# A change to a kernel

A Trainium2 kernel in Tile. Each change is traced through the code before it is run; then its result is given, and at the end why.

## The inputs

From the reference program:

~~~python
D_MODEL = 1024
BATCH = 1
SEQ = 2048
DEPTH = 1
CHUNK = 64
N_MIXERS = 2
CONV_WIDTH = 3
N_HEADS = 16
HEAD_DIM = D_MODEL // N_HEADS
LEFT_CHUNKS = 8
BAND = (LEFT_CHUNKS + 1) * CHUNK
MAX_REL_DIST = 256
N_REL = 2 * MAX_REL_DIST + 1
D_FF = (((8 * D_MODEL + 2) // 3 + 255) // 256) * 256
N_CONV_LAYERS = (DEPTH + N_MIXERS - 1) // N_MIXERS
N_ATTN_LAYERS = DEPTH // N_MIXERS
N_ADA = 6
RMS_EPS = 1e-6
NEG_INF = -1e30
kernel_name = "hybrid_conv_chunkattn_sandwich_adaln"
_drawn_inputs = setup_inputs
def setup_inputs(seed: int = 0) -> dict:
    key = jax.random.key(seed)
    ks = jax.random.split(key, 14)
    f32 = jnp.float32
    sd = D_MODEL ** -0.5
    x = jax.random.normal(ks[0], (BATCH, SEQ, D_MODEL), f32)
    c = jax.random.normal(ks[1], (BATCH, D_MODEL), f32)
    ada_w = jax.random.normal(ks[2], (DEPTH, D_MODEL, N_ADA * D_MODEL), f32) * (0.5 * sd)
    ada_b = jax.random.normal(ks[3], (DEPTH, N_ADA * D_MODEL), f32) * 0.02
    norm_gains = 1.0 + 0.02 * jax.random.normal(ks[4], (DEPTH, 4, D_MODEL), f32)
    conv_w_in = jax.random.normal(ks[5], (N_CONV_LAYERS, D_MODEL, 3 * D_MODEL), f32) * sd
    conv_w = jax.random.normal(ks[6], (N_CONV_LAYERS, CONV_WIDTH, D_MODEL), f32) * (CONV_WIDTH ** -0.5)
    conv_w_out = jax.random.normal(ks[7], (N_CONV_LAYERS, D_MODEL, D_MODEL), f32) * sd
    attn_w_qkv = jax.random.normal(ks[8], (N_ATTN_LAYERS, D_MODEL, 3 * D_MODEL), f32) * sd
    attn_rel_bias = jax.random.normal(ks[9], (N_ATTN_LAYERS, N_HEADS, N_REL), f32) * 0.1
    attn_w_out = jax.random.normal(ks[10], (N_ATTN_LAYERS, D_MODEL, D_MODEL), f32) * sd
    ffn_w_gate_up = jax.random.normal(ks[11], (DEPTH, D_MODEL, 2 * D_FF), f32) * sd
    ffn_w_down = jax.random.normal(ks[12], (DEPTH, D_FF, D_MODEL), f32) * (D_FF ** -0.5)
    return {"x": x, "c": c, "ada_w": ada_w, "ada_b": ada_b, "norm_gains": norm_gains,
            "conv_w_in": conv_w_in, "conv_w": conv_w, "conv_w_out": conv_w_out,
            "attn_w_qkv": attn_w_qkv, "attn_rel_bias": attn_rel_bias, "attn_w_out": attn_w_out,
            "ffn_w_gate_up": ffn_w_gate_up, "ffn_w_down": ffn_w_down}
def setup_inputs(seed=0):
    import zlib
    import numpy as np
    out = dict(_drawn_inputs(seed))
    spreads = {}
    factors = {'norm_gains': 3.769}
    for name, (base, spread) in spreads.items():
        noise = np.random.default_rng([zlib.crc32(name.encode()), seed]).standard_normal(out[name].shape)
        drawn = base * np.exp(spread * noise) if base else spread * noise
        out[name] = __import__('jax').numpy.asarray(drawn.astype(out[name].dtype))
    for name, factor in factors.items():
        out[name] = (out[name] * factor).astype(out[name].dtype)
    return out
~~~

## The kernel

This version passes the check below. Parts that the changes do not touch are left out, as marked.

~~~python
from contextlib import ExitStack
from functools import partial
import numpy as np
import concourse.bass as bass
import concourse.tile as tile
from concourse import mybir
from concourse._compat import with_exitstack
F32 = mybir.dt.float32
F32R = mybir.dt.float32r
AF = mybir.ActivationFunctionType
ALU = mybir.AluOpType
P = 128
D = 1024
T = 2048
FF = 2816
KD = D // P
NF = FF // P
FH = NF // 2
EPS = 1e-6
CH = 512
NU = 2
KQ = FH // 2
QW = KQ * 2 * P
PARTS = ((0, 512), (512, 1024), (1024, QW))
LEAD = 3
UNSPLIT = {"P5": "c"}
EARLY = 5
# ... lines 28 to 34 stand in the diff
LEAD_TURN = ("P1", "P2", "P7", "P6", "P5", "P3", "P4")
STEP_TURN = ("P1", "P2", "P6", "P5", "P3", "P7", "P4")
INNER_TURN = ("P1", "P7", "P6", "P4", "P5", "P2", "P3")
EARLY_TURN = ("P1", "P2", "P6", "P7", "P5", "P4", "P3")
FIRST_OF = {"P1": "11", "P7": "22", "P6": "21", "P3": "12"}
SECOND_OF = {"P2": "11", "P5": "22", "P4": "21"}
LAST_OF = {"P2": "11", "P5": "22", "P4": "21", "P3": "12"}
PLAIN = {"P2": 0, "P3": 0, "P7": 1, "P4": 1}
RAW_BLOCK = {"P1": 0, "P2": 3, "P3": 2}
@with_exitstack
def hybrid_conv_layer(
    ctx: ExitStack,
    tc: tile.TileContext,
    x: bass.AP,
    xt_d: bass.AP,
    vec: bass.AP,
    eye: bass.AP,
    ada1: bass.AP,
    ada: bass.AP,
    c_row: bass.AP,
    w_in: bass.AP,
    w_out: bass.AP,
    w_gu: bass.AP,
    w_down: bass.AP,
    w_rest: bass.AP,
    out: bass.AP,
):
    nc = tc.nc
    class Engine:
        def __init__(self, engine):
            self.engine = engine
        def __getattr__(self, op):
            f = getattr(self.engine, op)
            def emit(*args, **kwargs):
                return tc.keep_in_program_order(f(*args, **kwargs))
            return emit
    V, A, PE, G, SP = map(Engine, (nc.vector, nc.scalar, nc.tensor, nc.gpsimd, nc.sync))
    const = ctx.enter_context(tc.tile_pool(name="const", bufs=1))
    bigs, pairs, raws, sb = (ctx.enter_context(tc.tile_pool(name=n, bufs=1)) for n in ("bigs", "pairs", "raws", "sb"))
    dram = ctx.enter_context(tc.tile_pool(name="dram", bufs=1, space=bass.MemoryType.DRAM))
    ps = ctx.enter_context(tc.tile_pool(name="ps", bufs=1, space=bass.MemoryType.PSUM))
    def big(name, dt=F32):
        return bigs.tile([P, 4, CH], dt, tag="big", bufs=NBIG, name=name)
    def raw(name):
        return raws.tile([P, CH], F32, tag="raw", bufs=NRAW, name=name)
    def pair(name):
        return pairs.tile([P, 2, CH], F32, tag="wp", bufs=NWP, name=name)
    def tmp(name):
        return sb.tile([P, CH + 2], F32, tag="tmp", bufs=NTMP, name=name)
    def small(n, name):
        return sb.tile([P, n], F32, tag="small", bufs=16, name=name)
    def bank(name):
        return ps.tile([P, CH], F32, tag="mm", bufs=8, name=name)
    now = [0]
    waiting = []
    def later(slots, f):
        waiting.append((now[0] + slots, len(waiting), f))
    def run(gen):
        def step():
            n = next(gen, None)
            if n is not None:
                later(n, step)
        step()
    def due():
        while True:
            ready = [w for w in waiting if w[0] <= now[0]]
            if not ready:
                return
            for w in sorted(ready, key=lambda w: w[:2]):
                waiting.remove(w)
                w[2]()
    def spare_bank():
        s = slots[min(int(now[0]), len(slots) - 1)]
        return s.ph.kind in ("in", "gu") or s.op not in ("P1", "P2")
    vt = const.tile([P, 112 + 24], F32, name="vt")[:, :112]
    A.dma_start(vt, vec)
    ident = const.tile([P, P], F32, name="ident")
    c_half = [tmp(f"c1_{h}")[:, :CH] for h in range(2)]
    for h in range(2):
        A.dma_start(c_half[h], c_row[:, h * CH : (h + 1) * CH].to_broadcast((P, CH)))
# ... lines 115 to 134 left out
    def mods_later(ms, pace):
        s2 = {(m, h): sb.tile([P, KD], F32, tag="ms", bufs=4, name=f"ms{m}_{h}") for m in ms for h in range(2)}
        for h in range(2):
# ... lines 138 to 148 left out
            yield pace
            load(1)
            yield pace
            A.activation(row, row, AF.Silu)
            load(2)
            yield pace
            for i, (m, n) in enumerate(todo):
# ... lines 156 to 158 left out
                yield pace
# ... lines 160 to 174 left out
    def root(v, name):
        q = sb.tile([P, 4], F32, tag="q", bufs=8, name=name + "q")
        G.tensor_tensor(q, v, mhalf, ALU.pow)
# ... lines 178 to 196 left out
    def spread_later(q, name, put, lag=4):
        dg = diagonal(q, name)
        yield lag
        put(spread(dg, name))
    def keep_row(q, name):
        row = scratch([CH], name + "w")
        later(8, lambda: A.dma_start(row.rearrange("(p t) -> p t", t=4), q))
# ... lines 204 to 234 left out
        v = small(4, name + "v")
        V.tensor_tensor(v, s[0], s[1], ALU.add)
        V.tensor_scalar(v, v, EPS, None, ALU.add)
        yield 1
        q = yield from root(v, name)
        yield 1
        yield from spread_later(q, name, put, 6)
    def scratch(shape, name):
        return dram.tile(shape, F32, name=name)
    ops = ("A11", "A12", "A22", "S1", "S2", "S3", "S4")
    y_d = [{o: scratch([P, 4, CH], f"y{u}{o}") for o in ops} for u in range(NU)]
    act_d = [{o: scratch([P, FH, CH], f"act{u}{o}") for o in ops} for u in range(NU)]
    z_d = [[scratch([P, KD, CH], f"z{u}{c}") for c in range(2)] for u in range(NU)]
    x1_d = [[scratch([P, KD, CH], f"x1{u}{c}") for c in range(2)] for u in range(NU)]
    inner_d = {o: {i: scratch([P, KQ, CH], f"f{o}{i}") for i in ("S1", "S2", "S3", "S4")} for o in ops}
    weights = {"in": w_in, "out": w_out, "gu": w_gu, "down": w_down}
    kept = {}
    def width(kind, grp):
        return CH
    def load_block(kind, grp, b):
        n = width(kind, grp)
        t = raw(f"{kind}{grp}b{b}")
        SP.dma_start(t[:, :n], weights[kind][grp, b][:, :n])
        return t[:, :n]
    class Blocks:
        NEEDS = {"P1": ("11",), "P2": ("21",), "P7": ("12", "22"), "P6": ("12", "22", "11+")}
        AFTER = {"P5": ("P2", "P6")}
        FROM = {"11": 0, "12": 1, "22": 2, "21": 3, "11+": 0}
        def __init__(self, kind, grp):
            self.kind, self.grp, self.b, self.split, self.summed = kind, grp, {}, {}, set()
        def load(self, op):
            for i in self.NEEDS.get(op, ()):
                if i not in self.b:
                    self.b[i] = load_block(self.kind, self.grp, self.FROM[i])
        def sum(self, op):
            b = self.b
            if op in ("P7", "P6") and "T3" not in self.summed:
                self.summed.add("T3")
                V.tensor_tensor(b["12"], b["22"], b["12"], ALU.subtract)
            if op == "P6":
                V.tensor_tensor(b["11+"], b["12"], b["11+"], ALU.add)
            if op == "P5":
                V.tensor_tensor(b["21"], b["21"], b["11+"], ALU.subtract)
                V.tensor_tensor(b["11+"], b["22"], b["11+"], ALU.subtract)
        def operand(self, op):
            return self.b[{"P1": "11", "P2": "21", "P3": "22", "P4": "21", "P5": "11+", "P6": "11+", "P7": "12"}[op]]
    class Between(Blocks):
        TURN = ("P1", "P3", "P5", "P2", "P7", "P6", "P4")
        NEEDS = {"P1": ("11",), "P3": ("22",), "P5": ("12",), "P2": ("21",)}
        AFTER = {"P5": ("P1",), "P6": ("P5",), "P4": ("P2",)}
        def sum(self, op):
            b = self.b
            if op == "P5":
                V.tensor_tensor(b["11"], b["12"], b["11"], ALU.subtract)
            elif op == "P7":
                V.tensor_tensor(b["12"], b["22"], b["12"], ALU.subtract)
            elif op == "P6":
                V.tensor_tensor(b["11"], b["22"], b["11"], ALU.subtract)
            elif op == "P4":
                V.tensor_tensor(b["21"], b["21"], b["11"], ALU.subtract)
        def operand(self, op):
            return self.b[{"P1": "11", "P3": "22", "P5": "11", "P2": "21", "P7": "12", "P6": "11", "P4": "21"}[op]]
    class Single:
        AFTER = {}
        def __init__(self, kind, grp, cols):
            self.kind, self.grp, self.cols = kind, grp, cols
        def load(self, op):
            self.t = raw(f"{self.kind}{self.grp}{op}")[:, : self.cols.stop - self.cols.start]
            if op in ("P1", "P2", "P3"):
                src = weights[self.kind][self.grp, {"P1": 0, "P2": 3, "P3": 2}[op]]
            else:
                src = kept[self.kind, self.grp, op]
            SP.dma_start(self.t, src[:, self.cols])
        def sum(self, op):
            pass
        def operand(self, op):
            return self.t
    def block_sums(pace, E, load, n, store):
        b11, b12 = load(0), load(1)
        yield pace
# ... lines 315 to 331 stand in the diff
            for op in ("P5", "P7", "P6", "P4"):
                kept[kind, grp, op] = scratch([P, CH], f"k{kind}{grp}{op}")
            store = lambda op, t, grp=grp: A.dma_start(kept[kind, grp, op], t)
            yield from block_sums(pace, G, partial(load_block, kind, grp), CH, store)
    outer_w = {op: [w_down[b, v] for v in range(4)] + [w_rest[b]] for op, b in RAW_BLOCK.items()}
    inner_w, rest_w = {}, {}
    def from_hbm(src, name):
        t = raw(name)
        SP.dma_start(t[:, : src.shape[-1]], src)
        return t
    def outer_sums(pace, E):
        for op in ("P5", "P7", "P6", "P4"):
            outer_w[op] = [scratch([P, QW], f"kdown{op}{v}") for v in range(4)] + [scratch([P, CH], f"kdown{op}r")]
        for v in range(5):
            for c0, c1 in PARTS if v < 4 else ((0, CH),):
                part = lambda t, c0=c0, c1=c1: t[:, c0:c1]
                src = [w_down[b, v] if v < 4 else w_rest[b] for b in range(4)]
                load = lambda b, src=src, part=part, v=v: from_hbm(part(src[b]), f"down{v}b{b}")
                store = lambda op, t, part=part, v=v, n=c1 - c0: A.dma_start(part(outer_w[op][v]), t[:, :n])
                yield from block_sums(pace, E, load, c1 - c0, store)
    def inner_sums(op, c0, c1, pace, E):
        src = outer_w[op]
        load = lambda v: from_hbm(src[v][:, c0:c1], f"downq{op}{v}")
        store = lambda o, t: A.dma_start(inner_w[op, o][:, c0:c1], t[:, : c1 - c0])
        yield from block_sums(pace, E, load, c1 - c0, store)
# ... lines 357 to 365 stand in the diff
            inner_w[op, o] = scratch([P, QW], f"qdown{op}{o}")
# ... lines 367 to 373 stand in the diff
            return t
        def store(i, t):
            A.dma_start(inner_d[o][i][:, m, :], t)
        x21, x22 = load(1, m), load(1, KQ + m)
        yield pace
# ... lines 379 to 395 stand in the diff
            self.op, self.i, self.part, self.split = op, i, part, {}
            self.n = 4 * P if part < 2 or i in PLAIN else 2 * P
        def load(self, _):
            op, i = self.op, self.i
            c0, c1 = PARTS[self.part]
            src = outer_w[op][RAW_BLOCK[i]] if i in RAW_BLOCK else inner_w[op, i]
            self.t = raw(f"down{op}{i}")
            SP.dma_start(self.t[:, : c1 - c0], src[:, c0:c1])
            if self.n > c1 - c0:
                rest = rest_w[op] if i == "P4" else outer_w[op][4][:, : 2 * P] if i == "P2" else outer_w[op][4][:, 2 * P :]
                SP.dma_start(self.t[:, c1 - c0 : self.n], rest)
        def sum(self, op):
            pass
        def operand(self, op):
            return self.t[:, : self.n]
    class Weight:
        def __init__(self, kind, grp, op, of, keep=False, ks=None, whole_words=False):
            self.whole_words = whole_words
            self.kind, self.grp, self.op, self.of, self.keep = kind, grp, op, of, keep
            self.key = (kind, grp, op)
            self.n = of.n if kind == "down" else CH
            if ks:
                self.n = len(ks) * P
                self.of = Single(kind, grp, slice(ks[0] * P, (ks[-1] + 1) * P))
            elif of:
                of.split[op] = self
        def whole(self):
            if self.of is None:
                self.w = pair(f"{self.kind}{self.grp}{self.op}k")
                SP.dma_start(self.w[:, :, : self.n], kept[self.key][:, :, : self.n])
        def blocks(self):
            if self.of:
                self.of.load(self.op)
        def sums(self):
            if self.of:
                for op in self.of.AFTER.get(self.op, ()):
                    advance("low", self.of.split[op].place)
                self.of.sum(self.op)
        def high(self):
            if self.of:
                self.t = self.of.operand(self.op)
                if self.whole_words:
                    return
                self.w = pair(f"{self.kind}{self.grp}{self.op}")
                A.copy(self.w[:, 0, : self.n].bitcast(F32R), self.t)
        def low(self):
            if self.of and not self.whole_words:
                w, n = self.w, self.n
                V.tensor_tensor(w[:, 1, :n].bitcast(F32R), self.t, w[:, 0, :n], ALU.subtract)
                if self.keep:
                    kept[self.key] = scratch([P, 2, CH], f"k{self.kind}{self.grp}{self.op}")
                    E, lag = (SP, 1) if self.kind == "gu" else (A, 2)
                    later(lag, lambda: E.dma_start(kept[self.key][:, :, :n], w[:, :, :n]))
    class Phase:
        def __init__(self, kind, u):
            self.kind, self.u, self.name = kind, u, f"{kind}{u}"
            self.A = {}
            if kind == "in":
                turn = ((0,), (1,), (2,), (3,)) if u == 0 else ((1,), (0, 2), (3,))
                self.groups = [(f, j) for js in turn for f in "cCb" for j in js]
            elif kind == "gu":
                self.groups = [("g", f + FH * i) for f in range(FH) for i in range(2)]
            else:
                self.groups = [("z", i) for i in range(4)]
            self.state = [Group(self, n, *g) for n, g in enumerate(self.groups)] if kind != "down" else []
    class Slot:
        def __init__(self, ph, n, op, sub=0):
            self.ph, self.n, self.op, self.sub = ph, n, op, sub
            self.g = ph.state[n]
            self.key, self.ks, subs = 0, range(4), 1
            if ph.kind == "out" and op in ("P1", "P2"):
                self.ks, subs = (range(3), range(3, 4))[sub], 2
            self.first, self.last = sub == 0, sub == subs - 1
            if ph.kind == "in":
                self.grp = 3 * self.g.i + "cCb".index(self.g.what)
            else:
                self.grp = n
    class Step:
        def __init__(self, ph, op, i, part):
            self.ph, self.op, self.i, self.part, self.n = ph, op, i, part, -1
            units = [(k, g) for k in range(KQ) for g in range(2)][4 * part : 4 * part + 4]
            if part == 2 and i in PLAIN:
                units += [(KQ, g) for g in range(2)]
            self.units = units
    def resident(ph):
        early = EARLY if ph.name == "in0" else LEAD
        s = [Slot(ph, n, op) for op in LEAD_TURN for n in range(early if op in ("P1", "P2") else LEAD)]
        for n in range(LEAD, len(ph.groups)):
# ... lines 484 to 487 left out
            s += [Slot(ph, n, "P6"), Slot(ph, n, "P7")]
            if n > LEAD:
                s.append(Slot(ph, n - 1, "P4"))
            s.append(Slot(ph, n, "P5"))
        return s + [Slot(ph, n, "P3"), Slot(ph, n, "P4")]
# ... lines 493 to 498 left out
    class Group:
# ... lines 500 to 519 left out
        def after(self, op):
# ... lines 521 to 526 left out
            elif op == "P6":
                self.c21 = self.dst("21")
                A.copy(self.c21, self.pa)
            elif op == "P5":
                self.c22 = self.dst("22")
                A.copy(self.c22, self.pa)
            elif op == "P4":
# ... lines 534 to 538 left out
            if op in ("P5", "P7") and {"P5", "P7"} <= self.done:
# ... lines 540 to 559 left out
        def taps(self, u, j, pos):
# ... lines 561 to 568 left out
            lag = 2.5 if self.n < LEAD else 1.5
            later(lag, lambda: A.activation(t, u[:, 2:], AF.Copy, scale=w(2)))
            later(lag + (0.5 if self.n < LEAD else 1), rest)
        def ready_b(self, c):
            if self.n < LEAD:
                later(3, partial(self.gated, c))
            else:
                self.gated(c)
        def gated(self, c):
# ... lines 578 to 588 left out
            if c == "12":
                for op, pos in ("A11", 0), ("A12", 2):
                    if own:
                        later(0.5, partial(own[op][0], t[:, pos, :]))
                        later(1, partial(own[op][1], t[:, pos, :]))
                    else:
                        later(1, partial(store_operands, y_d[ph.u], self.i, (op, t[:, pos, :])))
            self.done.add("gated" + c)
            if {"gated12", "gated21"} <= self.done:
                run(sums(t, y_d[ph.u], self.i, f"{self.name}s", own))
        def ready_g(self, c):
            if c in ("11", "21"):
                t = self.c11 if c == "11" else self.c21
                later(2 if c == "11" else 1.5, lambda: A.activation(t, t, AF.Silu))
            elif c == "12":
                V.tensor_tensor(self.act(0), self.pa, self.c11, ALU.mult)
            if c == "21":
                later(2.5, self.last_g)
        def last_g(self):
            ph, k = self.ph, self.i % FH
            V.tensor_tensor(self.act(1), self.c21, self.c22, ALU.mult)
            if self.i >= FH:
                place = k if k == FH - 1 else k // 2 + KQ * (k % 2)
                later(1, partial(store_operands, act_d[ph.u], place, ("A11", ph.y[k][:, 0, :]), ("A12", ph.y[k][:, 2, :])))
                run(sums(ph.y[k], act_d[ph.u], place, f"{self.name}s"))
# ... lines 614 to 624 left out
    def add_square(acc, key, z, name, E=G, lag=1, in_turn=True):
# ... lines 626 to 633 left out
        else:
            sq = tmp(name)
            square(sq)
            later(lag, lambda: E.tensor_tensor(acc[key][:, :CH], acc[key][:, :CH], sq[:, :CH], ALU.add))
# ... lines 638 to 641 left out
    def sums(t, d, k, name, own=None):
        s1, s2, s4 = (tmp(f"{name}{i}")[:, :CH] for i in (1, 2, 4))
        store = partial(store_operands, d, k)
        yield 1
        V.tensor_tensor(s1, t[:, 1, :], t[:, 3, :], ALU.add)
        later(3 if own else 0, partial(store, ("A22", t[:, 3, :])))
        yield 1
        V.tensor_tensor(s2, s1, t[:, 0, :], ALU.subtract)
        G.tensor_tensor(t[:, 1, :], t[:, 0, :], t[:, 1, :], ALU.subtract)
        if own:
            own["S1"][0](s1)
            later(2, partial(own["S1"][1], s1))
        else:
            store(("S1", s1))
        yield 1
        G.tensor_tensor(s4, t[:, 2, :], s2, ALU.subtract)
        if own:
            own["S2"][0](s2)
            later(1, partial(own["S2"][1], s2))
        else:
            store(("S2", s2))
        yield 1
        store(("S3", t[:, 1, :]))
        yield 1
        store(("S4", s4))
# ... lines 667 to 678 left out
    class Features:
# ... lines 680 to 697 left out
        SOURCE = {"A11": "a", "A12": "b", "S3": "e", "S2": "a", "S1": "c", "S4": "b", "A22": "d"}
# ... lines 699 to 712 left out
        def s3(self):
            self.t["e"] = big(f"{self.ph.name}e")
            self.upper("S3", less=("a", "c"))
# ... lines 716 to 719 left out
    def normalized(f, at, early):
        for op, off, step in (
# ... lines 722 to 728 left out
            ("P7", -11, partial(f.load, "c")), ("P7", -8, partial(f.scale, "c")), ("P7", -7, partial(f.shift, "c")),
            ("P7", -6, f.s3), ("P7", -5, partial(f.lower, "S3", (0, 1))), ("P7", -4, partial(f.lower, "S3", (2, 3))),
            ("P6", -12, partial(f.load, "d")), ("P6", -7, partial(f.scale, "d")), ("P6", -6, partial(f.shift, "d")),
            ("P6", -5, f.s1), ("P6", -4, partial(f.upper, "S2", less=("c", "a"))),
            ("P6", -4, partial(f.lower, "S2", (0, 1))), ("P6", -3, partial(f.lower, "S2", (2, 3))),
            ("P5", -6, partial(f.high, "S1")), ("P5", -5, partial(f.low, "S1")),
            ("P3", -8, f.s4), ("P3", -6, partial(f.high, "S4")), ("P3", -5, partial(f.low, "S4")),
            ("P4", -7, partial(f.high, "A22")), ("P4", -6, partial(f.low, "A22")),
        ):
            at(op, off - early, step)
    def loaded(ph, slots, first):
        d = y_d[ph.u]
        tiles = {}
        for n, s in enumerate(slots):
            if s.n == 0:
                op = FEATURES[s.op]
# ... lines 745 to 761 left out
                if op in ("A11", "A12", "S1", "S2"):
                    if s.sub == 0:
# ... lines 764 to 774 left out
                        ahead = 8 if op in ("S1", "S2") else 6
                        schedule(first + n - ahead, partial(load, k=k))
                        schedule(first + n - ahead + 3, partial(upper, k))
                        schedule(first + n - ahead + 4, partial(lower, k=k))
                    continue
                schedule(first + n - 6, load)
                schedule(first + n - 4, upper)
                schedule(first + n - 3, lower)
    def streamed(ph, steps, first):
        tiles, of = [], {}
        ph.at = of
        for n, s in enumerate(steps):
            for k, g in s.units:
                if g == 0 and k < KQ:
                    tiles.append((n, s.op, s.i, k))
            if s.units[-1][0] == KQ and (s.op, "rest", PLAIN[s.i]) not in of:
                rest(ph, s.op, PLAIN[s.i], first + n)
        for j in range(0, len(tiles), 4):
# ... lines 793 to 796 left out
            def load(four=four, t=t, j=j):
                t[0] = big(f"down0x{j}")
                x = 0
                while x < len(four):
                    _, op, i, k = four[x]
                    m = sum(four[y][1:3] == (op, i) for y in range(x, len(four)))
                    o = FEATURES[op]
                    if i in ("P1", "P2", "P4"):
                        src = act_d[i == "P4"][o][:, (0 if i == "P1" else KQ) + k :][:, :m, :]
                    else:
                        src = inner_d[o][FEATURES[i]][:, k : k + m, :]
# ... lines 808 to 816 left out
            sums = any(op == "P1" and i in ("P5", "P6", "P7") and k == KQ - 1 for _, op, i, k in four)
            ready = 4 if sums else -X_LOAD
            schedule(first + max(n - X_LOAD, ready), load)
            schedule(first + max(n - X_HIGH, ready + 1), upper)
            schedule(first + max(n - X_LOW, ready + 2), lower)
    def rest(ph, op, u, at):
        t = {}
        ph.at[op, "rest", u] = t, 0
        def load():
# ... lines 826 to 828 left out
            SP.dma_start(t[0], act_d[u][FEATURES[op]][:, FH - 1 :, :])
# ... lines 830 to 835 left out
        schedule(at - 6, load)
        schedule(at - 4, upper)
        schedule(at - 3, lower)
    phases = [Phase(k, u) for k, u in (("in", 0), ("out", 0), ("in", 1), ("out", 1),
                                       ("gu", 0), ("gu", 1), ("down", 0))]
    slots, first, own = [], {}, {}
# ... lines 842 to 852 left out
    def schedule(slot, f):
        events.setdefault(max(slot, 0), []).append(f)
    order, of = [], {}
# ... lines 856 to 901 left out
    def after_out(ph, tok):
# ... lines 903 to 910 left out
        tiles = {}
# ... lines 912 to 920 left out
        for k in range(KD):
# ... lines 922 to 926 left out
            later(2, partial(add_square, acc, 0, xt, f"nq{u}{tok}{k}"))
            later(3, partial(A.dma_start, x1_d[u][tok][:, k, :], xt))
# ... lines 929 to 932 left out
    def after_down(ph, u, tok):
# ... lines 934 to 946 left out
        tiles = {}
# ... lines 948 to 953 left out
        for k in range(KD):
# ... lines 955 to 959 left out
            later(0.5 if tok else 1, partial(A.dma_start, out_tile(u, tok, k), xt))
# ... lines 961 to 971 left out
    def last_half(ph):
# ... lines 973 to 994 left out
        for k in LAST_TURN:
# ... lines 996 to 1001 left out
            else:
                (G if k in ON_POOL else V).tensor_tensor(xt, xt, z, ALU.add)
# ... lines 1004 to 1010 left out
    def inner_products(ph):
# ... lines 1012 to 1019 left out
        def done(u, tok, k):
# ... lines 1021 to 1028 left out
            else:
                add_square(ph.acc, (u, tok), t, f"down0q{u}{tok}{k}", V if tok and k < 4 else G, 0.5 if tok else 1, not tok)
                if (u, tok) == LAST:
                    later(1, scaled_z)
                    if n == KD - 1:
                        later(1.5, partial(all_but_one, ph))
            if n == KD:
                run(after_down(ph, u, tok))
        def evict(op, i, g):
# ... lines 1038 to 1040 left out
            to, base = {"P1": ("U", None), "P2": ("C11", "U"), "P6": ("U", "U"), "P5": ("C22", "U"),
                        "P3": ("C12", "C22"), "P4": ("U", "U"), "P7": ("U", "U")}[op]
            dst = tile_of(to, u, n)
            if op == "P7" and u:
# ... lines 1045 to 1055 left out
            else:
                V.tensor_tensor(dst, t, tile_of(base, u, n) if base and i in FIRST_OF else dst, ALU.add)
                if op == "P7":
                    c22 = tile_of("C22", u, n)
                    V.tensor_tensor(c22, t, c22, ALU.add)
            if LAST_OF.get(i) == c and op in ("P2", "P3", "P7", "P4"):
                tok, up = {"P2": (0, 0), "P3": (0, 1), "P7": (1, 1), "P4": (1, 0)}[op]
                done(u, tok, n + 4 * up)
        def product(s, only=None):
            op, i = s.op, s.i
            kind = {"P2": "pb", "P7": "pd", "P4": "pd"}.get(i, "pa")
            if (op, i) not in ph.bank:
                if i in ("P1", "P2", "P7"):
                    ph.bank[op, kind] = [bank(f"down0P{op}{kind}_{g}") for g in range(2)]
                ph.bank[op, i] = ph.bank[op, kind]
            final = (KQ if i in PLAIN else KQ - 1)
            for x, (k, g) in enumerate(s.units):
# ... lines 1073 to 1075 left out
                t, j = ph.at[op, i, k] if k < KQ else ph.at[op, "rest", PLAIN[i]]
# ... lines 1077 to 1079 left out
                PE.matmul(acc, wh, hi, start=k == 0 and i in ("P1", "P2", "P7"), stop=False, skip_group_check=True)
# ... lines 1081 to 1085 left out
    for ph in phases:
# ... lines 1087 to 1095 left out
        def tile_ready(tok, n, zt, ph=ph):
            later(1, partial(SP.dma_start, z_d[ph.u][tok][:, n, :], zt))
        def half_ready(tok, ph=ph):
            run(after_out(ph, tok))
# ... lines 1100 to 1102 left out
    def start():
# ... lines 1104 to 1291 left out
        follow(5, range(1))
        advance("low", 8)
        follow(6, range(1))
        products(7, range(4), range(1))
        for k in range(4):
            shift("c", k)
        advance("low", 9)
        products(8, range(4), range(1))
        follow(7, range(1))
        products(9, range(4), range(1))
        f.t["e"] = big(f"{ph.name}e")
        def e(k):
            V.tensor_tensor(f.t["e"][:, k, :], f.t["a"][:, k, :], f.t["c"][:, k, :], ALU.subtract)
            upper("S3", k)
        e(0)
        advance("high", 10)
        e(1)
        follow(8, range(1))
        advance("low", 10)
        lower("S3", 0)
        advance("high", 11)
        advance("low", 11)
        follow(9, range(1))
        lower("S3", 1)
        e(2)
        advance("high", 12)
        e(3)
        advance("low", 12)
        lower("S3", 2)
        lower("S3", 3)
        products(10, range(2))
        products(10, range(2, 4))
        passed(10)
        for k in range(4):
            mult("d", k)
            shift("d", k)
        advance("sums", 15)
        advance("high", 15)
        for k in range(4):
            V.tensor_tensor(f.t["a"][:, k, :], f.t["d"][:, k, :], f.t["e"][:, k, :], ALU.subtract)
            upper("S2", k)
            if k:
                advance("low", 12 + k)
                lower("S2", k - 1)
        lower("S2", 3)
        follow(10)
        ph.whole = {op: f.t[key] for op, key in UNSPLIT.items()}
        for k in range(4):
            V.tensor_tensor(f.t["c"][:, k, :], f.t["c"][:, k, :], f.t["d"][:, k, :], ALU.add)
            if k:
                advance("sums", 15 + k)
        advance("high", 18)
        f.s4()
        for i, step in ((15, partial(f.high, "S4")), (16, partial(f.low, "S4")),
                        (17, partial(f.high, "A22")), (18, partial(f.low, "A22")),
                        (22, partial(f.high, "S1")), (23, partial(f.low, "S1"))):
            schedule(i, step)
    for ph in phases[1:]:
        f = first[ph.name]
        if ph.kind in ("out", "down"):
            (loaded if ph.kind == "out" else streamed)(ph, own[ph.name], f)
            continue
        turn = {}
        for i, s in enumerate(slots):
            if s.ph is ph and s.n == 0 and s.op not in turn:
                turn[s.op] = i
        def at(op, off, fn, turn=turn):
            schedule(turn[op] + off, fn)
        if ph.kind == "in":
            rb_in = {}
            for tok in range(2):
                g = ph.u * 2 + tok
                schedule(f - 69 + 26 * tok, lambda g=g, tok=tok: run(norm_of_rows(g, f"r{g}", partial(put, rb_in, tok))))
            normalized(Features(ph, from_xt(ph.u), rb_in, 0), at, 0)
        else:
            rb = {}
            src = lambda t, tok, kk, u=ph.u: SP.dma_start(t, x1_d[u][tok][:, kk * 4 : kk * 4 + 4, :])
            for tok, op in ((0, "P1"), (1, "P7")):
                go = lambda u=ph.u, tok=tok, rb=rb: run(repeat_later(rb1[u, tok], f"h{u}{tok}", partial(put, rb, tok)))
                at(op, -18 - 2 * ph.u, go)
# ... lines 1372 to 1383 stand in the diff
    schedule(gu1 + 4, lambda: run(mods_later((5,), 1.25)))
    schedule(len(slots) - 2, lambda: before_last(phases[-1]))
    def multiply(s, ks=None, follow=True):
        g, op = s.g, s.op
        ks = ks or s.ks
        if s.first and op in ("P1", "P2", "P7") and ks[0] == 0:
            t = bank(f"{s.ph.name}{op}_{s.n}")
            setattr(g, {"P1": "pa", "P2": "pb", "P7": "pd"}[op], t)
        acc = {"P2": "pb", "P7": "pd", "P4": "pd"}.get(op, "pa")
        acc = getattr(g, acc)
        if s.w.whole_words:
            for k in ks:
                PE.matmul(acc, s.w.t[:, k * P : (k + 1) * P], s.ph.whole[op][:, k, :], start=False,
                          stop=k == s.ks[-1], skip_group_check=True)
            if follow:
                g.after(op)
            return
        hi, lo = s.ph.A[FEATURES[op], s.key]
        begin = s.first and op in ("P1", "P2", "P7")
        last = s.last and ks[-1] == s.ks[-1]
        for k in ks:
            c = slice((k - s.ks[0]) * P, (k - s.ks[0] + 1) * P)
            wh, wl = s.w.w[:, 0, c].bitcast(F32R), s.w.w[:, 1, c].bitcast(F32R)
            PE.matmul(acc, wh, hi[:, k, :], start=begin and k == 0, stop=False, skip_group_check=True)
            PE.matmul(acc, wl, hi[:, k, :], start=False, stop=False, skip_group_check=True)
            PE.matmul(acc, wh, lo[:, k, :], start=False, stop=last and k == ks[-1], skip_group_check=True)
        if last and follow:
            g.after(op)
    start()
    for i, s in enumerate(slots):
        if i < 3 * LEAD + 2 * (EARLY - LEAD):
            continue
        now[0] = i
        supply(i)
        for f in events.pop(i, []):
            f()
        due()
        if i >= len(slots) - 3:
            a, b, c = slots[-3:]
            for x, g in (((a, 0), (b, 0)), ((c, 0), (a, 1)), ((b, 1), (c, 1)))[i - len(slots) + 3]:
                s.ph.product(x, g)
        elif s.ph.last:
            s.ph.product(s)
        else:
            multiply(s)
        now[0] = i + 0.5
        due()
    while waiting:
        now[0] += 1
        due()
def kernel(x, c, ada_w, ada_b, norm_gains, conv_w_in, conv_w, conv_w_out,
           attn_w_qkv, attn_rel_bias, attn_w_out, ffn_w_gate_up, ffn_w_down):
    import concourse.bacc as bacc
    from concourse.bass_utils import run_bass_kernel_spmd
    cont = np.ascontiguousarray
    asn = np.asarray
    def blocks(w, pairs):
        w = asn(w)
        half = w.shape[0] // 2
        r = np.zeros((len(pairs), 4, P, CH), np.float32)
        for n, (c1, c2) in enumerate(pairs):
            for b, (h, c) in enumerate(((0, c1), (0, c2), (1, c2), (1, c1))):
                t = w[h * half : (h + 1) * half, c * P : (c + 1) * P]
                r[n, b] = t.reshape(4, P, P).transpose(1, 0, 2).reshape(P, CH)
        return r
    QUADS = ((0, 0), (0, 1), (1, 1), (1, 0))
    wd = asn(ffn_w_down)[0].reshape(2, FH, P, 2, 4, P)
    quads, rest = np.zeros((4, 4, P, QW), np.float32), np.zeros((4, P, CH), np.float32)
    for b, (h, up) in enumerate(QUADS):
        for v, (kh, gh) in enumerate(QUADS):
            t = wd[h, kh : 2 * KQ : 2, :, up, 2 * gh : 2 * gh + 2, :]
            quads[b, v] = t.transpose(1, 0, 2, 3).reshape(P, QW)
        rest[b] = wd[h, FH - 1, :, up].reshape(P, CH)
    aw = asn(ada_w)[0]
    in_pairs = [p for j in range(4) for p in ((8 + j, 16 + j), (12 + j, 20 + j), (j, 4 + j))]
    gu_pairs = [(f + FH * i, NF + f + FH * i) for f in range(FH) for i in range(2)]
    arrays = {
        "x_d": cont(asn(x)[0]),
        "xt_d": cont(asn(x)[0].reshape(T // CH, CH, 2, 4, P).transpose(0, 2, 4, 3, 1)).reshape(T // CH, 2, P, 4 * CH),
        "vec_d": cont(np.concatenate([
# ... lines 1464 to 1483 left out
~~~

## The check

Each version is built for the chip and then run in the instruction-level simulator with its race detector on. The run must end, and the outputs must be finite and agree with the reference within bounds. A version can fail by a data race, a semaphore race, a deadlock, NaN or inf, wrong values, a read of memory that it has not written, or a refusal by the build. The simulator fills memory that was never written with NaN and refuses most reads of bytes that still belong to an earlier tile. Tile gives a tile its slot at its first write; tiles of one tag take their slots in the order in which the code first writes them, while other ready work may be reordered; a deadlock over slots is found when the kernel is built. The race detector takes semaphore waits and drains, with what follows from them, as order. Queue order serves between TensorE's matmuls and transposes, except in the row-tile case below; on another engine it does not order a compute instruction's write after an earlier compute instruction's read, whatever the distance. It also counts as data races, when nothing orders them, two engines on one PSUM bank and 32-partition quadrant, reads included; two matmuls from different row tiles of one tiling mode into one bank and quadrant; and two Pool instructions in which different Q7 cores both read or both write the same 16 partitions, the cores being counted from each operand's start partition. A wait on an engine's compute instruction covers its earlier compute instructions. Most reads of SBUF or PSUM bytes last written under another tensor's name are refused, padding included.

## Change 1, to the kernel above

~~~diff
--- before.py
+++ after.py
@@ -28,7 +28,8 @@
 WHOLE, BLOCKS, SUMS, HIGH, LOW = 5, 9, 7, 5, 4
 X_LOAD, X_HIGH, X_LOW = 6, 4, 3
 GU1_EARLY = 0
-INNER_AT, INNER_EVERY = (20, 40, 150, 170, 60, 190, 210), 6
+INNER_AT = (8, 74, 89, 104, 119, 162, 186)
+INNER_EVERY = (9, 5, 5, 5, 5, 8, 8)
 NBIG, NWP, NRAW, NTMP, NRB = 17, 7, 16, 10, 2
 VB, VG, VW, VC = 0, 48, 80, 104
 FEATURES = {"P1": "A11", "P2": "A12", "P3": "S4", "P4": "A22", "P5": "S1", "P6": "S2", "P7": "S3"}
@@ -315,17 +316,17 @@
         b22 = load(2)
         yield pace
         E.tensor_tensor(b11[:, :n], b12[:, :n], b11[:, :n], ALU.subtract)
-        later(3, partial(store, "P5", b11))
+        later(2, partial(store, "P5", b11))
         b21 = load(3)
         yield pace
         E.tensor_tensor(b12[:, :n], b22[:, :n], b12[:, :n], ALU.subtract)
-        later(3, partial(store, "P7", b12))
+        later(2, partial(store, "P7", b12))
         yield pace
         E.tensor_tensor(b22[:, :n], b22[:, :n], b11[:, :n], ALU.subtract)
-        later(3, partial(store, "P6", b22))
+        later(2, partial(store, "P6", b22))
         yield pace
         E.tensor_tensor(b21[:, :n], b21[:, :n], b22[:, :n], ALU.subtract)
-        later(3, partial(store, "P4", b21))
+        later(2, partial(store, "P4", b21))
         yield pace
     def sums_later(kind, grps, pace):
         for grp in grps:
@@ -357,9 +358,9 @@
     def inner_rest(op, E):
         t = from_hbm(outer_w[op][4], f"downr{op}")
         rest_w[op] = scratch([P, 2 * P], f"rdown{op}")
-        yield 3
+        yield 2
         E.tensor_tensor(t[:, : 2 * P], t[:, : 2 * P], t[:, 2 * P :], ALU.subtract)
-        yield 3
+        yield 2
         A.dma_start(rest_w[op], t[:, : 2 * P])
     def all_inner_sums(op, first, every, pace, E):
         for o in ("P5", "P7", "P6", "P4"):
@@ -367,7 +368,7 @@
         for n, (c0, c1) in enumerate(PARTS):
             schedule(first + n * every, lambda c0=c0, c1=c1: run(inner_sums(op, c0, c1, pace, E)))
         schedule(first + len(PARTS) * every - 1, lambda: run(inner_rest(op, E)))
-    def feature_sums(o, m, pace, E):
+    def feature_sums(o, m, pace, lag, E):
         def load(u, k):
             t = raw(f"x{o}{u}{k}")
             SP.dma_start(t, act_d[u][o][:, k, :])
@@ -379,17 +380,17 @@
         x11 = load(0, m)
         yield pace
         E.tensor_tensor(x22, x21, x22, ALU.add)
-        later(3, partial(store, "S1", x22))
+        later(lag, partial(store, "S1", x22))
         x12 = load(0, KQ + m)
         yield pace
         E.tensor_tensor(x21, x11, x21, ALU.subtract)
-        later(3, partial(store, "S3", x21))
+        later(lag, partial(store, "S3", x21))
         yield pace
         E.tensor_tensor(x11, x22, x11, ALU.subtract)
-        later(3, partial(store, "S2", x11))
+        later(lag, partial(store, "S2", x11))
         yield pace
         E.tensor_tensor(x12, x12, x11, ALU.subtract)
-        later(3, partial(store, "S4", x12))
+        later(lag, partial(store, "S4", x12))
     class Piece:
         AFTER = {}
         def __init__(self, op, i, part):
@@ -1372,12 +1373,13 @@
             normalized(Features(ph, src, rb, 1), at, GU1_EARLY * ph.u)
     schedule(24, lambda: run(sums_later("out", range(4), 2)))
     gu0, gu1, down = (first[n] for n in ("gu0", "gu1", "down0"))
-    schedule(gu0 + 64, lambda: run(outer_sums(1.0, G)))
+    schedule(gu0 + 4, lambda: run(outer_sums(0.95, V)))
     for n, op in enumerate(STEP_TURN):
-        all_inner_sums(op, gu0 + INNER_AT[n], INNER_EVERY, 1.5, V)
+        all_inner_sums(op, gu0 + INNER_AT[n], INNER_EVERY[n], 1.25, V)
     for m in range(KQ):
         for n, op in enumerate(STEP_TURN):
-            schedule(gu1 + 28 * (m + 1) + 10 + 4 * n, lambda op=op, m=m: run(feature_sums(FEATURES[op], m, 1.0, V)))
+            at = (28 * (m + 1) + 10 + 4 * n, 1.0, 3) if m < KQ - 1 else (149 + 10 * n, 1.0, 3) if n else (149, 0.7, 1.5)
+            schedule(gu1 + at[0], lambda op=op, m=m, at=at: run(feature_sums(FEATURES[op], m, *at[1:], V)))
     schedule(first["out0"] - 2, lambda: run(mods_later((3,), 1.25)))
     schedule(first["out0"] - 23, lambda: run(mods_later((2,), 1.0)))
     schedule(first["in1"] + 60, lambda: run(mods_later((4,), 1.25)))
~~~

### Trace

**Step 1. The hunks.**
1. `INNER_AT` gets new start slots and `INNER_EVERY` becomes a tuple. This affects when tag "raw" tiles (16 buffers) and `inner_w` DRAM are used.
2. `block_sums`: the four stores are issued 2 slots after their sums rather than 3.
3. `inner_rest`: its two yields go from 3 to 2.
4. `feature_sums` takes a `lag`, which sets when its stores into `inner_d` are issued.
5. `outer_sums` moves from `gu0 + 64` on G to `gu0 + 4` on V. Inner pace is 1.25, `INNER_EVERY[n]` is indexed, and the m = 4 feature sums move to `149 + 10 * n`.

**Step 2. Arguments and names.** `feature_sums(FEATURES[op], m, *at[1:], V)` gives `(o, m, pace, lag, E)` in the new order. The lambda binds `at=at`, so each call keeps its own tuple. Does the tuple `at` break the earlier `def at(op, off, fn, turn=turn)`? `normalized` receives that function as an argument and calls it inside its own loop, before the rebinding. Both tuples have seven entries, as does `STEP_TURN`.

**Step 3. Duration of the outer sums.** `due()` runs at whole and half slots, so a yield of 0.95 from slot 4 resumes at 5. One `block_sums` has six yields, hence six slots. There are 4 × 3 + 1 = 13 blocks, or 78 slots, from gu0+4 to gu0+82. The first block loads at 4, 5 and 6, with sums at 6, 7, 8, 9 and stores at 8 to 11. The last starts at 76, sums at 78 to 81, and stores P5, P7, P6, P4 at 80, 81, 82, 83.

**Step 4. Can an inner sum read `kdown` before it is stored?** `STEP_TURN` with `INNER_AT` gives P1 8, P2 74, P6 89, P5 104, P3 119, P7 162, P4 186. P1, P2 and P3 read the inputs `w_down` and `w_rest` through `RAW_BLOCK`. P6 is the first to read a `kdown` scratch: part 0 loads at 89, and the final store was written at 83. `src = outer_w[op]` is evaluated when the generator starts, after `outer_sums` has put the scratches in place. P6's `inner_rest` runs at 89 + 15 − 1 = 103 and reads `outer_w["P6"][4]`, stored at 82. Every read follows its write in code, and these are Tile DRAM tiles whose accesses are tracked.

**Step 5. Are the inner results ready for `Piece.load`?** A pace of 1.25 rounds to 1.5, so one inner sum lasts 9 slots. P4 is last: parts at 186, 194, 202; the final sum is at 209.5 and its store at 211.5. Its rest loads at 209 and stores at 213. A gu phase has 22 × 7 = 154 slots, so down0 begins near gu0+308. About ninety slots remain.

**Step 6. Does the raw tag run out of 16 slots and lock?** Outer and inner sums now overlap gu0's lead section. The class chosen for gu0 is in omitted lines; taking `Blocks` for the groups after the lead, with loads 9 ahead and last reads at `low` 4 ahead, live tiles in code order are as follows.
- Slot 8: outer four, inner two, making 6.
- Slot 14: group 3's "11" and "21", then three new loads, outer four, inner four, making 13.
- Slot 20: weights 9, outer 4, inner 3, making 16. The inner `b21` comes after `low` has freed a "12".
- Slot 83: weights 9, outer 1, inner 5, making 15.
- Slot 90: weights 9, the part from 84 four, P6's first part two, P2's rest one, making 16.

At 20 and 90 this is full but not above the count. Would one more tile be a cycle? The waiting load is on SP. The next releases are V sums such as `E.tensor_tensor(b22[:, :n], b22[:, :n], b11[:, :n], ...)` and A stores, whose inputs were loaded earlier. Weight sums use loads two slots old, so V is not waiting on the blocked load. An overshoot would stall SP and not close a loop.

**Step 7. The move from G to V.** Operands are SBUF float32 raw tiles starting at partition 0, both inputs in one quadrant, so the Vector-engine hang that the Trainium skill describes for two SBUF inputs in different quadrants does not arise. V reads what an SP DMA wrote and A stores what V wrote; both pairs are dependencies that Tile turns into waits. A store issued a slot sooner only makes A wait.

**Step 8. Producers of the m = 4 feature sums.** Loads touch `act_d[u][o]` places 4 and 9, that is k = 8 and k = 9. Place 9 comes from group n = 19 of gu1. Groups from n = 4 start at 7n − 2 in the phase's own slots, which is 7n counted from gu1, assuming the omitted lines hold P1, P2 and the previous P3, which makes the total 154. P4 of group 19 is then near 145. If the omitted `after` calls `ready_g("21")` there, `later(2.5, self.last_g)` gives 147.5, and the A11 store is at 148.5. The n = 0 sum loads A11 at 149. The other features are stored by 152.5 and read from 159 on. The margin at 149 is 0.5 slot.

**Step 9. Consumers of the m = 4 sums.** For n = 0, a pace of 0.7 still rounds to 1. Sums fall at 151 to 154, with stores S1 152.5, S3 153.5, S2 154.5, S4 155.5. With down0 at gu1+156, that is −3.5, −2.5, −1.5 and −0.5. `ready = 4 if sums else -X_LOAD` holds P1's reads of S1, S2, S3 at k = 4 until down0+4. S4 serves P3, last in `INNER_TURN`.

For n = 1, start 159, the last store is at 167, down0+11. With 21 steps for each outer product, P2 starts at 21. Its first tile of a sum with k = 4 belongs to inner P7, near step 26, loaded about 20. n = 2 ends at 21 against 42; n = 6 ends at 61 against 126. The step order is in omitted lines, yet the gap grows by 11 with each n.

**Step 10. Raw tiles in gu1 and down0.** A feature sum holds four tiles for about six slots each. Spaced 10 apart they add at most four to the `Piece` loads, one per step and freed about five slots later. P4's inner parts overlap the m = 0 feature sums from gu1+38.

**Step 11. Weighing.** No ordering fault was found. Of the spots counted, the tightest are the raw tag reaching 16 near gu0+20 and 90, and the A11 read at gu1+149. The riskiest new access is the P1 read of `inner_d["A11"]` at k = 4, closed by `ready = 4`, with S2 stored at −1.5. The forecast is a pass, with a slot deadlock as the leading alternative.

Verdict before the run: it passes the check (chance of passing: 82 in 100).

### Result

The version passed the check.

## Why change 1 passed

A near version deadlocked:

~~~text
DeadlockException: Deadlock detected!
Tile gu18b0_9040 (needed by I-9041, InstDMACopy from kernel.py::70) is waiting for a slot of tag 'raw' of pool 'raws' (bufs=16); all of that tag's slots are held by down4b0_8895, down4b1_8897, down4b2_8936, down4b3_8967, downqP50_8943, downqP51_8945, downqP52_8865, downqP52_8984, downqP53_8900, downqP53_9016, gu17b2_8869, gu17b3_8811, gu18b0_8961, gu18b1_9036, gu18b2_9038, gu18b3_8986.
If the tiles on a line above must be live at the same time, raise bufs= for their tag or give some of them another tag.
  line 1480, in kernel: with tile.TileContext(nc) as tc:
~~~

From that version to this one (the hunks that bear on the fault; 3 others are left out):

~~~diff
--- before.py
+++ after.py
@@ -317,15 +317,15 @@
         yield pace
         E.tensor_tensor(b11[:, :n], b12[:, :n], b11[:, :n], ALU.subtract)
-        later(3, partial(store, "P5", b11))
+        later(2, partial(store, "P5", b11))
         b21 = load(3)
         yield pace
         E.tensor_tensor(b12[:, :n], b22[:, :n], b12[:, :n], ALU.subtract)
-        later(3, partial(store, "P7", b12))
+        later(2, partial(store, "P7", b12))
         yield pace
         E.tensor_tensor(b22[:, :n], b22[:, :n], b11[:, :n], ALU.subtract)
-        later(3, partial(store, "P6", b22))
+        later(2, partial(store, "P6", b22))
         yield pace
         E.tensor_tensor(b21[:, :n], b21[:, :n], b22[:, :n], ALU.subtract)
-        later(3, partial(store, "P4", b21))
+        later(2, partial(store, "P4", b21))
         yield pace
     def sums_later(kind, grps, pace):
@@ -1374,10 +1374,11 @@
     schedule(24, lambda: run(sums_later("out", range(4), 2)))
     gu0, gu1, down = (first[n] for n in ("gu0", "gu1", "down0"))
-    schedule(gu0 + 4, lambda: run(outer_sums(1.1, V)))
+    schedule(gu0 + 4, lambda: run(outer_sums(0.95, V)))
     for n, op in enumerate(STEP_TURN):
-        all_inner_sums(op, gu0 + INNER_AT[n], INNER_EVERY[n], 1.5, V)
+        all_inner_sums(op, gu0 + INNER_AT[n], INNER_EVERY[n], 1.25, V)
     for m in range(KQ):
         for n, op in enumerate(STEP_TURN):
-            schedule(gu1 + 28 * (m + 1) + 10 + (4 if m < KQ - 1 else 10) * n, lambda op=op, m=m: run(feature_sums(FEATURES[op], m, 1.0, V)))
+            at = (28 * (m + 1) + 10 + 4 * n, 1.0, 3) if m < KQ - 1 else (149 + 10 * n, 1.0, 3) if n else (149, 0.7, 1.5)
+            schedule(gu1 + at[0], lambda op=op, m=m, at=at: run(feature_sums(FEATURES[op], m, *at[1:], V)))
     schedule(first["out0"] - 2, lambda: run(mods_later((3,), 1.25)))
     schedule(first["out0"] - 23, lambda: run(mods_later((2,), 1.0)))
~~~

The raw tag is where it could most easily have broken. Outer block sums, inner sums and `gu` weights share 16 slots.

The near version's message fits gu0+118, the second `gu18b0` being the "11+" load. `outer_sums(1.1, V)` steps 1.5 slots, so a block lasts 9 and the thirteenth starts at 112. At 118 its first store, 115 + 3, follows `supply(i)`, so four `down4` tiles are live. P5's parts from 109 and 114 hold two and four, because `later(3, ...)` puts the older P6 store at 118 as well. Six weights make 16, and `gu18b0_9040` is the seventeenth.

Here `outer_sums(0.95, V)` steps one slot, and its last store is at 83. `later(2, ...)` puts that P6 store at 117. At 118 the count in code order is no `down4`, five `downqP5` and nine weights: 14. The pace line alone removes four. Changing 1.5 to 1.25 alters nothing, since both step 1.5.

The rule: a tile needing a slot while all 16 are held, with their releases behind the blocked load, is a deadlock. The exact cycle is not printed; likely the program order kept by `keep_in_program_order` puts the releases behind the blocked load.

On a chip. No chip run of this version is shown, and a pass in the simulator leaves that open.

The trace in hindsight. Step 6 chose the right resource, but its closing reason is wrong.

Step 6, "An overshoot would stall SP and not close a loop": the near version's seventeenth tile was a deadlock.

Step 6's "inner four" at 14 and "the part from 84 four" at 90 hold: the P6 sums that run in `due()` at 14 and 90, after `supply(i)`, still read the tile that was stored first.

Step 6, "weights 9" at 83 and 90 holds in code order. Both are 7n − 8, as is 118, where the message shows six and one waiting. The totals stay 15 and 16. Step 11 repeats 16 for 90.

Steps 6, 8 and 9 leaned on left-out lines; the message's two `gu18b0` confirm `Blocks`. Step 6 skipped gu0+118. The pass settles the doubts about slots and the 149 load for the simulator.

To carry over. When sums sharing one tile tag are retimed, round each pace to the half-slots at which `due()` runs and count live tiles in code order wherever the streams overlap, stores due in the same slot included. Treat one tile over `bufs` as a possible build deadlock, not a stall.
